# A change to a kernel

A Trainium2 kernel in raw Bass for eight cores. Each change is traced through the code before it is run; then its result is given, and at the end why.

## The inputs

From the reference program:

~~~python
D_MODEL = 1024
BATCH = 32
SEQ = 2048
DEPTH = 1
MIX_W = D_MODEL
POOL_W = (3 * D_MODEL) // 8
SSM_W = (3 * D_MODEL) // 8
ATT_W = D_MODEL - POOL_W - SSM_W
IN_W = 2 * MIX_W
POOL_WINDOWS = (2, 4, 8, 16)
POOL_GROUPS = len(POOL_WINDOWS)
POOL_GW = POOL_W // POOL_GROUPS
SSM_GROUP = 16
SSM_NG = SSM_W // SSM_GROUP
SSM_N = 64
DT_MIN = 1e-3
DT_MAX = 1e-1
N_MEM = 256
MEM_HEADS = 4
MEM_HD = ATT_W // MEM_HEADS
EPS = 1e-6
def setup_inputs(seed: int = 0) -> dict:
    key = jax.random.key(seed)
    ks = jax.random.split(key, 20)
    f32 = jnp.float32
    nrm = lambda k, shape, s: jax.random.normal(k, shape, f32) * s
    n_idx = jnp.arange(SSM_N, dtype=f32)
    a_re = -0.5 + nrm(ks[5], (DEPTH, SSM_NG, SSM_N), 1e-2)
    a_im = math.pi * n_idx[None, None, :] + nrm(ks[6], (DEPTH, SSM_NG, SSM_N), 1e-2)
    log_dt = jax.random.uniform(ks[7], (DEPTH, SSM_NG), f32, math.log(DT_MIN), math.log(DT_MAX))
    return {
        "x": nrm(ks[0], (BATCH, SEQ, D_MODEL), 1.0),
        "mem": nrm(ks[1], (BATCH, N_MEM, D_MODEL), 1.0),
        "g_pre": 1.0 + nrm(ks[2], (DEPTH, D_MODEL), 0.02),
        "w_in": nrm(ks[3], (DEPTH, D_MODEL, IN_W), D_MODEL ** -0.5),
        "w_pool": nrm(ks[4], (DEPTH, POOL_GROUPS, POOL_GW, POOL_GW), POOL_GW ** -0.5),
        "pool_scale": 1.0 + nrm(ks[8], (DEPTH, POOL_W), 0.02),
        "a_re": a_re,
        "a_im": a_im,
        "log_dt": log_dt,
        "b_re": nrm(ks[9], (DEPTH, SSM_NG, SSM_N, SSM_GROUP), (2 * SSM_GROUP) ** -0.5),
        "b_im": nrm(ks[10], (DEPTH, SSM_NG, SSM_N, SSM_GROUP), (2 * SSM_GROUP) ** -0.5),
        "c_re": nrm(ks[11], (DEPTH, SSM_NG, SSM_GROUP, SSM_N), (2 * SSM_N) ** -0.5),
        "c_im": nrm(ks[12], (DEPTH, SSM_NG, SSM_GROUP, SSM_N), (2 * SSM_N) ** -0.5),
        "d_skip": nrm(ks[13], (DEPTH, SSM_W), 1.0),
        "w_glu": nrm(ks[14], (DEPTH, SSM_W, 2 * SSM_W), SSM_W ** -0.5),
        "g_mem": 1.0 + nrm(ks[15], (DEPTH, D_MODEL), 0.02),
        "w_kv": nrm(ks[16], (DEPTH, D_MODEL, 2 * ATT_W), D_MODEL ** -0.5),
        "w_out": nrm(ks[17], (DEPTH, MIX_W, D_MODEL), MIX_W ** -0.5),
        "g_post": 1.0 + nrm(ks[18], (DEPTH, D_MODEL), 0.02),
    }
~~~

## The kernel

This version passes the check below. Parts that the changes do not touch are left out, as marked.

~~~python
import contextlib
import math
import numpy as np
import concourse.bass as bass
import concourse.mybir as mybir
from concourse.bass_utils import run_bass_kernel_spmd
F32 = mybir.dt.float32
BF16 = mybir.dt.bfloat16
AF = mybir.ActivationFunctionType
ALU = mybir.AluOpType
N_CORES = 8
D = 1024
# ... lines 13 to 18 left out
T = 1024
# ... lines 20 to 28 left out
    def v(self, dims=None, off=0, p0=0, np_=128):
        if dims is None:
            dims = [[1, self.n]]
        return bass.AP(self.tensor, self.off0 + p0 * self.pstep + off,
                       [[self.pstep, np_]] + [list(d) for d in dims])
class Sig:
    def __init__(self, nc, es, name, keys, unit=1):
        self.sem = es.enter_context(nc.semaphore(name))
        self.pos = {k: (i + 1) * unit for i, k in enumerate(keys)}
    def at(self, *key):
        return self.pos[key]
def build_nc(NB, L):
# ... lines 41 to 65 left out
    with contextlib.ExitStack() as es:
        def raw(name, n, dt):
            return es.enter_context(nc.sbuf_tensor(name, [128, n], dt))
        def sb(name, n, dt):
            return Area(raw(name, n, dt)[:])
        wi = sb("wi", 8 * 2048, BF16)
        wg = sb("wg", 3 * 768, BF16)
        wkv = sb("wkv", 8 * 512, BF16)
        W1 = [sb(f"W1{p}", 12 * 128, BF16) for p in "ri"]
        W3 = [sb(f"W3{p}", 12 * 128, BF16) for p in "ri"]
        Tg = sb("Tg", 24 * 128, BF16)
        cosT = sb("cosT", 12 * 129, F32)
        sinT = sb("sinT", 12 * 129, F32)
# ... lines 79 to 84 stand in the diff
        Vv = sb("Vv", 8 * 128, BF16)
        hT = sb("hT", 8 * 1024, BF16)
        xn = [sb(f"xn{k}", 1024, F32) for k in range(3)]
        hb = [sb(f"hb{k}", 1024, BF16) for k in range(2)]
        Um = sb("Um", 24 * 128, BF16)
        Ug = [sb(f"Ug{k}", 1024, BF16) for k in range(3)]
        Up = sb("Up", 3 * 1056, BF16)
# ... lines 92 to 102 left out
        late = raw("late", 11312, F32)
        lpos = [0]
        def carve(n, dt, reset=False):
# ... lines 106 to 108 left out
            c0 = lpos[0]
# ... lines 110 to 117 left out
        T1 = carve(2 * 4 * 129, F32)
        T2 = carve(516, F32)
        T3 = carve(516, F32)
# ... lines 121 to 123 left out
        sm = {k: carve(12, F32, k == "are") for k in ("are", "aim", "ldt", "dt", "ar", "ai", "c", "s", "t1", "t2",
# ... lines 125 to 131 left out
        tA, tB = Area(tAB.base[:, 0:864]), Area(tAB.base[:, 864:1728])
        Wr, Wi = carve(1536, F32), carve(1536, F32)
        CLr, CLi = carve(1728, F32), carve(1728, F32)
        identf = carve(128, F32)
# ... lines 136 to 138 left out
        Kb = Area(tAB.base.bitcast(BF16))
# ... lines 140 to 143 left out
        ps = es.enter_context(nc.psum_tensor("ps_all", [128, 4096], F32))
        tr = [Area(ps[:, 512 * k:512 * k + 512].bitcast(BF16)) for k in range(2)]
        pS = Area(ps[:, 0:1024])
        pA = Area(ps[:, 1024:2048])
        pB = Area(ps[:, 2048:3072])
        pX = Area(ps[:, 3072:4096])
        def sig(name, keys, unit=1):
            return Sig(nc, es, name, [k if isinstance(k, tuple) else (k,) for k in keys], unit)
        tn = range(N)
# ... lines 153 to 158 left out
        U = range(4)
        small_ld = sig("small_ld", range(5), 16)
        sm_ld = sig("sm_ld", range(3), 16)
        smb_ld = sig("smb_ld", range(4), 16)
        misc_ld = sig("misc_ld", range(4), 16)
        w_ld = [sig(f"w_stage{k}_ld", range(4), 16) for k in range(4)]
# ... lines 165 to 171 stand in the diff
        lam_arai = sig("lam_ar_ai", range(1))
        lam_trig = sig("lam_trig", range(4))
        w_cast = sig("w_cast", range(16))
# ... lines 175 to 179 left out
        Vones = sig("v_ones", range(1))
        wr_ready = sig("wr_ready", range(2))
        wtr = sig("w1_transposed", range(3))
        w1_cp = sig("w1_copied", range(3))
        cl_ready = sig("cl_ready", range(2))
# ... lines 185 to 191 stand in the diff
        fr_sq = sig("front_sq", fronts)
        fr_ms = sig("front_ms", fronts)
        fr_r = sig("front_rstd", fronts)
# ... lines 195 to 211 left out
        wedge = sig("window_edge", [(b, k) for b in range(NB) for k in range(3)])
        pdiff = sig("pool_diff", [(n, k) for n in tn for k in range(3)])
        pool_g = sig("pool_gated", [(n, k) for n in tn for k in range(3)])
# ... lines 215 to 223 stand in the diff
        ytr = sig("y_transposed", [(n, c) for n in tn for c in range(3)])
        yg_cp = sig("yg_copied", [(n, c) for n in tn for c in range(3)])
        glu_mm = sig("glu_matmul", [(n, u) for n in tn for u in range(6)])
        glu_t = sig("glu_tanh", [(n, u) for n in tn for u in range(6)])
        glu_m = sig("glu_mult", [(n, u) for n in tn for u in range(6)])
        ssm_g = sig("ssm_gated", [(n, u) for n in tn for u in range(6)])
        smm = sig("score_matmul", [(n, u, k) for n in tn for u in U for k in range(2)])
        pexp = sig("score_exp", [(n, u, k) for n in tn for u in U for k in range(2)])
# ... lines 232 to 248 left out
        def sync_program(e):
# ... lines 250 to 279 left out
            load(dsk, dskip_d, misc_ld, np_=16)
            load_front(("x", 0, 1))
            load_front(("x", 0, 2))
            for k in ("bre", "bim", "cre", "cim"):
                load(smb[k], sm_d[k], smb_ld)
            for j in range(3, 8):
# ... lines 286 to 299 stand in the diff
                    load_front(f)
                load_residual(n - 1, 0)
# ... lines 302 to 318 left out
        def scalar_program(e):
            def load_w(p):
                hf, dc = divmod(p, 8)
                e.dma_start(out=stage[p % 4].v(), in_=w_in_d[dc * 128:(dc + 1) * 128, hf * 1024:(hf + 1) * 1024]
                            ).then_inc(w_ld[p % 4].sem, 16)
            def cast_w(p):
                hf, dc = divmod(p, 8)
                e.wait_ge(w_ld[p % 4].sem, w_ld[p % 4].at(p // 4))
                m = 640 if hf == 0 else 1024
                e.activation(out=wi.v([[1, m]], off=dc * 2048 + hf * 1024), in_=stage[p % 4].v([[1, m]]), func=AF.Copy,
                             scale=small.v([[1, 1]], off=dc)).then_inc(w_cast.sem, 1)
            def square(front):
                q = fpos[front]
                e.wait_ge(x_ld[q % 3].sem, x_ld[q % 3].at(*front))
                if q > 0:
                    e.wait_ge(fr_sq.sem, fr_sq.at(*fronts[q - 1]))
                if q >= 3:
                    e.wait_ge(fr_h.sem, fr_h.at(*fronts[q - 3]))
                if q == 10:
                    e.wait_ge(kmm.sem, kmm.at(2))
                    e.wait_ge(w3_cp.sem, w3_cp.at(1))
                elif q > 10 and fronts[q - 1][2] == 7:
                    e.wait_ge(o_add.sem, o_add.at(fronts[q - 1][1] - 1, 7))
                unused = yaT if q < 10 else t1b
                e.activation(out=unused.v([[1, 1024]]), in_=xn[q % 3].v(), func=AF.Square,
                             accum_out=st_in.v([[1, 1]], off=4 * (q % 3))).then_inc(fr_sq.sem, 1)
            def hT_copy(n, j):
                e.wait_ge(fr_t.sem, fr_t.at("x", n, j))
                e.activation(out=hT.v([[1024, 8], [1, 128]], off=j * 128), in_=tr[j % 2].v([[128, 8], [1, 128]]),
                             func=AF.Copy).then_inc(hT_cp.sem, 1)
# ... lines 349 to 374 left out
            def den_inverse(n, u):
# ... lines 376 to 378 left out
                e.activation(out=ld.v(np_=64), in_=pX.v([[1, 512]], p0=64, np_=64), func=AF.Ln).then_inc(den.sem, 1)
# ... lines 380 to 391 left out
            def y_gelu(n, c):
# ... lines 393 to 395 left out
                e.activation(out=Um.v([[16, 8], [384, 8], [1, 16]], off=c * 128),
                             in_=pX.v([[128, 8], [16, 8], [1, 16]]), func=AF.Gelu_apprx_tanh).then_inc(gelu.sem, 1)
# ... lines 398 to 408 stand in the diff
                e.wait_ge(gmm.sem, gmm.at(n, k))
                if c == 6:
                    e.wait_ge(pvmm.sem, pvmm.at(n, 3))
                elif c == 7:
                    e.wait_ge(att_g.sem, att_g.at(n, 0))
                out = attg.v() if c >= 6 else Gt.v([[1, 1024]], off=c * 1024)
                e.activation(out=out, in_=(pA if k % 2 else pB).v(), func=AF.Silu).then_inc(gate.sem, 1)
            def kT_copy(b):
                e.wait_ge(kvmm.sem, kvmm.at(b, 0))
                e.activation(out=kT.v(), in_=pX.v([[1, 512]]), func=AF.Copy, scale=0.125).then_inc(kT_cp.sem, 1)
# ... lines 419 to 425 left out
            e.activation(out=sm["dt"].v(), in_=sm["ldt"].v(), func=AF.Exp).then_inc(lam_dt.sem, 1)
            e.wait_ge(lam_arai.sem, 1)
            e.activation(out=sm["mag"].v(), in_=sm["ar"].v(), func=AF.Exp).then_inc(lam_trig.sem, 1)
            e.activation(out=rQ.v(), in_=sm["ar"].v(), func=AF.Exp, scale=float(Q)).then_inc(lam_trig.sem, 1)
            e.activation(out=sm["s"].v(), in_=sm["ai"].v(), func=AF.Sin, scale=1.0 / 64).then_inc(lam_trig.sem, 1)
            e.activation(out=sm["c"].v(), in_=sm["ai"].v(), func=AF.Sin, scale=1.0 / 64,
                         bias=sm["hp"].v([[1, 1]])).then_inc(lam_trig.sem, 1)
            e.wait_ge(misc_ld.sem, misc_ld.at(3))
            e.activation(out=identb.v(), in_=identf.v(), func=AF.Copy).then_inc(ident_cp.sem, 1)
# ... lines 435 to 440 stand in the diff
                    e.activation(out=wi.v([[128, 3], [1, dims[1][1]]], off=dc * 2048 + 640 + o),
                                 in_=pX.v(dims, off=512 * (dc % 2) + off), func=AF.Copy,
                                 scale=small.v([[1, 1]], off=dc)).then_inc(fold_cp.sem, 1)
            for dc in range(8):
                cast_w(dc)
# ... lines 446 to 448 left out
                e.activation(out=wT[dc % 2].v(np_=96), in_=pA.v([[1, 512]], off=512 * (dc % 2), np_=96),
                             func=AF.Copy).then_inc(foldT_cp.sem, 1)
                e.wait_ge(w_cast.sem, w_cast.at(dc))
# ... lines 452 to 473 stand in the diff
            score_exp(0, 0, 1)
            den_inverse(0, 0)
# ... lines 476 to 491 left out
            for r in range(3):
                e.wait_ge(wtr.sem, wtr.at(r))
                for part in range(2):
                    ins = e.activation(out=W1[part].v([[1, 512]], off=512 * r), in_=pX.v([[1, 512]], off=512 * part),
                                       func=AF.Copy)
                ins.then_inc(w1_cp.sem, 1)
            e.wait_ge(cl_ready.sem, cl_ready.at(1))
# ... lines 499 to 509 stand in the diff
            yg_copy(0, 1)
            y_gelu(0, 2)
            yg_copy(0, 2)
            for n in range(1, N):
# ... lines 514 to 518 left out
                for j in range(8):
# ... lines 520 to 522 left out
                    if j + 3 < 8:
                        square(("x", n, j + 3))
                q_copy(n, 0)
                ug_copy(n, 0)
# ... lines 527 to 538 stand in the diff
                yg_copy(n, 0)
                pool_copy(n, 2)
# ... lines 541 to 558 left out
        def vector_program(e):
            cnt = [0]
# ... lines 561 to 573 left out
            def fill(out, val):
                e.memset(out, val).then_inc(vset.sem, 1)
                cnt[0] += 1
            def cp(out, a):
                if cnt[0]:
                    e.wait_ge(vset.sem, cnt[0])
                e.tensor_copy(out=out, in_=a).then_inc(vset.sem, 1)
                cnt[0] += 1
            t1, t2 = sm["t1"], sm["t2"]
            def cmul(outr, outi, ar_, ai_, br_, bi_, m1, m2):
                tt(m1, ar_, br_, ALU.mult)
                tt(m2, ai_, bi_, ALU.mult)
                tt(outr, m1, m2, ALU.subtract)
                tt(m1, ar_, bi_, ALU.mult)
                tt(m2, ai_, br_, ALU.mult)
                tt(outi, m1, m2, ALU.add)
            def csquare(cr, ci_):
                tt(t1.v(), cr.v(), cr.v(), ALU.mult)
                tt(t2.v(), ci_.v(), ci_.v(), ALU.mult)
                tt(ci_.v(), cr.v(), ci_.v(), ALU.mult)
                ts(ci_.v(), ci_.v(), 2.0, ALU.mult)
                tt(cr.v(), t1.v(), t2.v(), ALU.subtract)
            def h_scale(front):
                q = fpos[front]
                e.wait_ge(fr_r.sem, fr_r.at(*front))
                if q >= 2:
                    e.wait_ge(fr_t.sem, fr_t.at(*fronts[q - 2]))
                e.tensor_scalar(out=hb[q % 2].v(), in0=xn[q % 3].v(), scalar1=st_in.v([[1, 1]], off=4 * (q % 3) + 2),
                                scalar2=None, op0=ALU.mult).then_inc(fr_h.sem, 1)
            def u_copy(n, j):
                e.wait_ge(umm.sem, umm.at(n, j))
                e.tensor_copy(out=Um.v([[128, 24], [1, 16]], off=16 * j),
                              in_=pB.v([[16, 24], [1, 16]], off=512 * (j % 2))).then_inc(um_cp.sem, 1)
            def glu_mult(n, u):
                e.wait_ge(glu_t.sem, glu_t.at(n, u))
                if u > 0:
                    e.wait_ge(ssm_g.sem, ssm_g.at(n, u - 1))
                e.scalar_tensor_tensor(out=T3.v([[1, 512]]), in0=T2.v([[1, 512]]), scalar=1.0, in1=pX.v([[1, 512]]),
                                       op0=ALU.add, op1=ALU.mult).then_inc(glu_m.sem, 1)
            def carry_in(n, c):
                dst = T1.v([[516, 2], [129, 4], [1, 1]])
                if c > 0:
                    e.wait_ge(rout.sem, rout.at(n, c - 1, 7))
                elif n > 0:
                    e.wait_ge(rout.sem, rout.at(n - 1, 2, 7))
# ... lines 619 to 624 stand in the diff
                    e.tensor_copy(out=dst, in_=Hc.v([[12, 2], [1, 4], [1, 1]], off=4 * c)).then_inc(car_in.sem, 1)
            def rotate_in(n, c):
                d = [[128, 4], [1, 128]]
# ... lines 628 to 664 stand in the diff
                    if part == 1:
                        e.wait_ge(rout.sem, rout.at(n, c, 3))
                    e.tensor_tensor(out=T2.v(), in0=gr, in1=p, op=ALU.mult).then_inc(rout.sem, 1)
                    e.tensor_tensor(out=T3.v(), in0=gi, in1=q_, op=ALU.mult).then_inc(rout.sem, 1)
                    e.wait_ge(rout.sem, rout.at(n, c, 4 * part + 1))
                    e.tensor_tensor(out=Hs[c % 2].v([[128, 4], [1, 128]], off=512 * part), in0=T2.v(g), in1=T3.v(g),
                                    op=op).then_inc(rout.sem, 1)
                    e.tensor_tensor(out=Hc.v([[1, 4], [1, 1]], off=12 * part + 4 * c), in0=T2.v(one, off=128),
                                    in1=T3.v(one, off=128), op=op).then_inc(rout.sem, 1)
# ... lines 674 to 682 left out
            def att_scale(n, u):
                a, half = divmod(u, 2)
                e.wait_ge(den.sem, den.at(n, u, 2))
                if u == 0 and n > 0:
                    e.wait_ge(att_g.sem, att_g.at(n - 1, 1))
                for hh in range(2):
                    e.tensor_tensor(out=yaT.v([[1, 512]], off=1024 * a + 512 * half, p0=64 * hh, np_=64),
                                    in0=pX.v([[1, 512]], off=512 * hh, p0=64 * hh, np_=64),
                                    in1=ld.v(p0=64 * hh, np_=64), op=ALU.mult).then_inc(ya.sem, 1)
            def window_sum(n, k):
# ... lines 693 to 697 left out
                for h, (p0, np_, w) in enumerate(((0, 96, WINDOWS[k]), (96, 32, 16))):
                    e.tensor_tensor_scan(out=SS[k % 2].v([[1, 1040]], p0=p0, np_=np_),
                                         data0=Up.v([[1, 1040]], off=k * 1056 + 16, p0=p0, np_=np_),
                                         data1=Up.v([[1, 1040]], off=k * 1056 + 16 - w, p0=p0, np_=np_), initial=0.0,
# ... lines 702 to 711 left out
            def mem_copy(b):
                for j in range(2):
                    e.wait_ge(fr_t.sem, fr_t.at("m", b, j))
                    e.tensor_tensor(out=Um.v([[256, 8], [1, 128]], off=j * 128), in0=tr[j].v([[128, 8], [1, 128]]),
                                    in1=small.v([[1, 8], [0, 128]], off=8), op=ALU.mult).then_inc(memT_cp.sem, 1)
            def V_copy(b):
                e.wait_ge(kvmm.sem, kvmm.at(b, 1))
                for hh in range(2):
                    for mc in range(2):
                        e.tensor_copy(out=Vv.v([[512, 2], [1, 64]], off=(2 * hh + mc) * 128 + 64 * hh),
                                      in_=pX.v([[128, 2], [1, 64]], off=512 + 256 * mc + 64 * hh)).then_inc(V_cp.sem, 1)
# ... lines 723 to 727 left out
            tt(sm["ar"].v(), sm["are"].v(), sm["dt"].v(), ALU.mult)
            tt(sm["ai"].v(), sm["aim"].v(), sm["dt"].v(), ALU.mult, lam_arai)
            fill(Lr.v(one_), 1.0)
# ... lines 731 to 747 stand in the diff
            tt(t2.v(), sm["aim"].v(), sm["aim"].v(), ALU.mult)
            tt(dn.v(), t1.v(), t2.v(), ALU.add)
            e.wait_ge(vset.sem, cnt[0])
            e.reciprocal(out=dn.v(), in_=dn.v()).then_inc(vset.sem, 1)
            cnt[0] += 1
            tt(t1.v(), lm1.v(), sm["are"].v(), ALU.mult)
            tt(t2.v(), lam_i, sm["aim"].v(), ALU.mult)
            tt(cr.v(), t1.v(), t2.v(), ALU.add)
            tt(cr.v(), cr.v(), dn.v(), ALU.mult)
            tt(t1.v(), lam_i, sm["are"].v(), ALU.mult)
# ... lines 758 to 783 stand in the diff
            def w1_tables(half):
                o = 6 * half
                er, ei = Er.v([[1, 6], [12, 8], [0, 16]], off=o), Ei.v([[1, 6], [12, 8], [0, 16]], off=o)
                br = smb["bre"].v([[16, 6], [0, 8], [1, 16]], off=16 * o)
                bi = smb["bim"].v([[16, 6], [0, 8], [1, 16]], off=16 * o)
                d = [[128, 6], [16, 8], [1, 16]]
                cmul(Wr.v(d, off=128 * o), Wi.v(d, off=128 * o), er, ei, br, bi, tA.v(d), tB.v(d))
                e.wait_ge(vset.sem, cnt[0])
                e.nop().then_inc(wr_ready.sem, 1)
            def cl_tables(half):
# ... lines 794 to 802 left out
                tt(tB.v(d), lr, cim, ALU.mult)
                e.wait_ge(vset.sem, cnt[0])
                e.scalar_tensor_tensor(out=CLi.v(d, off=144 * o), in0=tA.v(d), scalar=-1.0, in1=tB.v(d), op0=ALU.mult,
                                       op1=ALU.subtract).then_inc(vset.sem, 1)
                cnt[0] += 1
# ... lines 808 to 834 stand in the diff
                                in0=pX.v([[128, 8], [1, 16]], np_=16), in1=Dg.v([[16, 8], [1, 16]], off=128 * r, np_=16),
                                op=ALU.add).then_inc(k_cp.sem, 1)
                e.tensor_copy(out=Kb.v([[128, 8], [1, 112]], off=1024 * r + 16, np_=16),
                              in_=pX.v([[128, 8], [1, 112]], off=16, np_=16)).then_inc(k_cp.sem, 1)
            window_sum(0, 0)
            e.wait_ge(k_cp.sem, k_cp.at(5))
# ... lines 841 to 904 left out
        def gpsimd_program(e):
            def front_rstd(front):
                q = fpos[front]
                o = 4 * (q % 3)
                e.wait_ge(fr_sq.sem, fr_sq.at(*front))
                e.tensor_scalar(out=st_in.v([[1, 1]], off=o + 1), in0=st_in.v([[1, 1]], off=o), scalar1=1.0 / D,
                                scalar2=EPS, op0=ALU.mult, op1=ALU.add).then_inc(fr_ms.sem, 1)
                e.wait_ge(fr_ms.sem, fr_ms.at(*front))
                e.tensor_tensor(out=st_in.v([[1, 1]], off=o + 2), in0=st_in.v([[1, 1]], off=o + 1),
                                in1=small.v([[1, 1]], off=20), op=ALU.pow).then_inc(fr_r.sem, 1)
# ... lines 915 to 927 left out
            def residual(n, j):
                e.wait_ge(o_n.sem, o_n.at(n, j))
                e.wait_ge(xr_ld[j % 2].sem, xr_ld[j % 2].at(n, j))
                e.tensor_tensor(out=xr[j % 2].v(), in0=xr[j % 2].v(), in1=t1f.v(), op=ALU.add).then_inc(o_add.sem, 1)
# ... lines 932 to 942 left out
            def halo_move(n):
                e.wait_ge(pdiff.sem, pdiff.at(n, 2))
                if tiles[n + 1][1] == 0:
                    e.memset(Up.v([[1056, 3], [1, 16]], off=16), 0.0).then_inc(halo.sem, 1)
# ... lines 947 to 959 stand in the diff
            for j in range(3, 8):
                front_rstd(("x", 0, j))
            front_rstd(("m", 0, 0))
            front_rstd(("m", 0, 1))
            e.wait_ge(fold_cp.sem, fold_cp.at(15))
            e.memset(Up.v([[1056, 3], [1, 32]]), 0.0).then_inc(halo.sem, 1)
            def ahead(n):
                q = fpos["x", n, 7] + 1 if n > 0 else 10
                for k in range(3):
                    front_rstd(fronts[q + k])
            att_gate(0, 0)
# ... lines 971 to 977 stand in the diff
            for k in range(3):
                pool_gate(0, k)
# ... lines 980 to 1008 left out
        def tensor_program(e):
            def transposes(front):
                q = fpos[front]
                kind, n, j = front
                e.wait_ge(fr_h.sem, fr_h.at(*front))
                if kind == "x" and j >= 2:
                    e.wait_ge(hT_cp.sem, hT_cp.at(n, j - 2))
                elif kind == "m":
                    if n == 0:
                        e.wait_ge(ug_cp.sem, ug_cp.at(0, 2))
                    else:
                        e.wait_ge(yg_cp.sem, yg_cp.at(n * NT - 1, 2))
                elif n > 0 and tiles[n][1] == 0:
                    e.wait_ge(memT_cp.sem, memT_cp.at(tiles[n][0], j))
                elif n > 0:
                    e.wait_ge(yg_cp.sem, yg_cp.at(n - 1, 1 + j))
                for dc in range(8):
                    ins = e.transpose(tr[j % 2].v([[1, 128]], off=dc * 128), hb[q % 2].v([[1, 128]], off=dc * 128),
                                      identb.v())
                ins.then_inc(fr_t.sem, 1)
            def u_block(n, j):
                e.wait_ge(hT_cp.sem, hT_cp.at(n, j))
                if j >= 2:
                    e.wait_ge(um_cp.sem, um_cp.at(n, j - 2))
                elif n > 0:
                    e.wait_ge(gate.sem, gate.at(n - 1, 6))
                for dc in range(8):
                    ins = e.matmul(pB.v([[1, 384]], off=512 * (j % 2)), lhsT=hT.v([[1, 128]], off=dc * 1024 + j * 128),
                                   rhs=wi.v([[1, 384]], off=dc * 2048), start=dc == 0, stop=dc == 7)
                ins.then_inc(umm.sem, 1)
# ... lines 1039 to 1052 left out
            def proj_half(bank, col, h):
                for dc in range(8):
                    ins = e.matmul(bank.v([[1, 512]], off=512 * h), lhsT=wi.v([[1, 128]], off=dc * 2048 + col),
# ... lines 1056 to 1067 left out
            def u_transpose(n, c):
# ... lines 1069 to 1075 left out
                for k in range(8):
                    ins = e.transpose(tr[c % 2].v([[1, 128]], off=k * 128),
                                      Um.v([[1, 128]], off=(8 * c + k) * 128), identb.v())
                ins.then_inc(utr.sem, 1)
            def state_in(n, c):
                e.wait_ge(ug_cp.sem, ug_cp.at(n, c))
                if n == 0 and c == 0:
                    e.wait_ge(w1_cp.sem, w1_cp.at(2))
                    e.wait_ge(k_cp.sem, k_cp.at(5))
# ... lines 1085 to 1088 left out
                elif c == 1:
                    e.wait_ge(rin.sem, rin.at(n, 0, 4))
                else:
                    e.wait_ge(gelu.sem, gelu.at(n, 0))
                for pp in range(4):
                    for part in range(2):
                        for h in range(2):
                            p, g = 4 * c + pp, 8 * c + 2 * pp + h
                            ins = e.matmul(pX.v([[1, 128]], off=512 * part + 128 * pp, p0=64 * h, np_=64),
                                           lhsT=W1[part].v([[1, 64]], off=p * 128 + 64 * h),
                                           rhs=Ug[c].v([[1, 128]], off=(2 * pp + h) * 128), start=True, stop=True)
                ins.then_inc(xmm.sem, 1)
# ... lines 1101 to 1107 stand in the diff
                        e.wait_ge(ya.sem, ya.at(n, 3, 1))
                elif c == 1:
                    e.wait_ge(rin.sem, rin.at(n, 2, 4))
# ... lines 1111 to 1117 left out
                e.wait_ge(rout.sem, rout.at(n, c, 6))
                for pp in range(4):
                    for part in range(2):
                        for h in range(2):
                            ins = e.matmul(pX.v([[1, 128]], off=512 * h + 128 * pp),
                                           lhsT=Hs[c % 2].v([[1, 128]], off=512 * part + 128 * pp, p0=64 * h, np_=64),
                                           rhs=W3[part].v([[1, 128]], off=(4 * c + pp) * 128, p0=64 * h, np_=64),
                                           start=False, stop=part == 1 and pp == 3)
                ins.then_inc(ymm.sem, 1)
            def y_transpose(n, c):
# ... lines 1128 to 1133 stand in the diff
                    ins = e.transpose(tr[(c + 1) % 2].v([[1, 128]], off=j * 128),
                                      Um.v([[1, 128]], off=j * 384 + c * 128), identb.v())
                ins.then_inc(ytr.sem, 1)
            def scores(n, u, mc):
                a, half = divmod(u, 2)
# ... lines 1139 to 1146 left out
                else:
                    e.wait_ge(pexp.sem, pexp.at(n, u - (1 - mc), 1 - mc))
                for hh in range(2):
                    ins = e.matmul(pS.v([[1, 512]], off=512 * hh),
# ... lines 1151 to 1154 left out
            def values(n, u):
# ... lines 1156 to 1163 left out
                for hh in range(2):
                    for mc in range(2):
                        ins = e.matmul(pX.v([[1, 512]], off=512 * hh),
# ... lines 1167 to 1169 left out
            def pool_chunk(n, k, h):
# ... lines 1171 to 1178 left out
                ins = proj_half(pB if k == 1 else pA, 640 + 128 * k, h)
# ... lines 1180 to 1212 left out
            def memory_kv(b):
# ... lines 1214 to 1221 left out
                for a in range(2):
                    for dc in range(8):
                        ins = e.matmul(pX.v([[1, 256]], off=256 * a), lhsT=wkv.v([[1, 128]], off=dc * 512 + a * 128),
                                       rhs=Um.v([[1, 256]], off=dc * 256), start=dc == 0, stop=dc == 7)
                ins.then_inc(kvmm.sem, 1)
                for mc in range(2):
                    for dc in range(8):
                        ins = e.matmul(pX.v([[1, 256]], off=512 + 256 * mc),
# ... lines 1230 to 1232 left out
            def fold():
                e.wait_ge(misc_ld.sem, misc_ld.at(3))
                for dc in range(8):
# ... lines 1236 to 1238 left out
                    for gi in range(4):
                        ins = e.transpose(pA.v([[1, 128]], off=512 * (dc % 2) + 128 * gi, np_=96),
# ... lines 1241 to 1245 left out
            def fold_matmul(dc):
# ... lines 1247 to 1251 left out
                for gi in range(4):
                    ins = e.matmul(pX.v([[1, 96]], off=512 * (dc % 2) + 96 * gi),
                                   lhsT=wT[dc % 2].v([[1, 128]], off=128 * gi, np_=96),
                                   rhs=wps.v([[1, 96]], off=96 * gi, np_=96), start=True, stop=True)
                ins.then_inc(fold_mm.sem, 1)
            def state_tables():
                for r in range(3):
# ... lines 1259 to 1261 left out
                    else:
                        e.wait_ge(w1_cp.sem, w1_cp.at(r - 1))
                    for pp in range(4):
                        for part, W in enumerate((Wr, Wi)):
# ... lines 1266 to 1296 stand in the diff
            q_chunk(0, 1)
            u_transpose(0, 2)
            memory_kv(0)
# ... lines 1300 to 1427 left out
        for p0, p1, w in ((0, 96, WINDOWS[k]), (96, 128, 16)):
# ... lines 1429 to 1435 left out
    sm = lambda a: f(a.reshape(12, 128).T)
# ... lines 1437 to 1444 left out
def kernel(**inputs):
    x = np.asarray(inputs["x"], dtype=np.float32)
    mem = np.asarray(inputs["mem"], dtype=np.float32)
    B, L, _ = x.shape
# ... lines 1449 to 1462 left out
~~~

## The check

Each version is built for the chip and then run in the instruction-level simulator with its race detector on. The run must end, and the outputs must be finite and agree with the reference within bounds. A version can fail by a data race, a semaphore race, a deadlock, NaN or inf, wrong values, a read of memory that it has not written, or a refusal by the build. The simulator fills memory that was never written with NaN and refuses most reads of bytes that still belong to an earlier tile.

## Change 1, to the kernel above

~~~diff
--- before.py
+++ after.py
@@ -79,6 +79,7 @@
         rQ = sb("rQ", 12, F32)
         gpost = sb("gpost", 1024, F32)
         identb = sb("identb", 128, BF16)
+        shift = sb("shift", 240, BF16)
         ctab = sb("ctab", 48, F32)
         small = sb("small", 32, F32)
         kT = sb("kT", 2 * 256, BF16)
@@ -165,7 +166,9 @@
         wkv_ld = sig("wkv_ld", range(8), 16)
         wg_ld = sig("wg_ld", range(3), 16)
         wo_ld = sig("wo_ld", range(8), 16)
-        T_ld = sig("T_ld", range(8), 16)
+        tmm = sig("t_matmul", range(3))
+        t_cp = sig("t_copied", range(3))
+        shift_set = sig("shift_set", range(2))
         vset = sig("v_setup", range(1000))
         ident_cp = sig("ident_copied", range(1))
         lam_dt = sig("lam_dt", range(1))
@@ -185,7 +188,6 @@
         w3_cp = sig("w3_copied", range(2))
         kmm = sig("k_matmul", range(3))
         k_cp = sig("k_copied", range(6))
-        t_zero = sig("t_zero", range(1))
         up_zero = sig("up_zero", range(1))
         wo_scaled = sig("wo_scaled", range(3))
         x_ld = [sig(f"x{k}_ld", [f for q, f in enumerate(fronts) if q % 3 == k], 16) for k in range(3)]
@@ -215,9 +217,10 @@
         gmm = sig("gate_matmul", [(n, k) for n in tn for k in range(8)])
         gate = sig("gate_silu", [(n, k) for n in tn for k in range(8)])
         xmm = sig("state_in_matmul", [(n, c) for n in tn for c in range(3)])
-        car_in = sig("carry_in", [(n, c) for n in tn for c in range(3)])
+        car_in = sig("carry_in", [(n, c, k) for n in tn for c in range(3) for k in range(2)])
         rin = sig("rotate_in", [(n, c, k) for n in tn for c in range(3) for k in range(6)])
-        scan = sig("state_scan", [(n, c, k) for n in tn for c in range(3) for k in range(8)])
+        decay = sig("decay_rows", [(n, c) for n in tn for c in range(3)])
+        scan = sig("state_scan", [(n, c, k) for n in tn for c in range(3) for k in range(2)])
         rout = sig("rotate_out", [(n, c, k) for n in tn for c in range(3) for k in range(8)])
         ymm = sig("y_matmul", [(n, c) for n in tn for c in range(3)])
         gelu = sig("y_gelu", [(n, c) for n in tn for c in range(3)])
@@ -286,14 +289,8 @@
                 load_front(("x", 0, j))
             for f in fronts[8:13]:
                 load_front(f)
-            e.wait_ge(k_cp.sem, k_cp.at(5))
-            e.wait_ge(t_zero.sem, 1)
-            for j in range(8):
-                w = 128 - 16 * j
-                e.dma_start(out=Tg.v([[128, 24], [1, w]], off=16 * j, p0=16 * j, np_=16),
-                            in_=Kb.v([[128, 24], [1, w]], np_=16)).then_inc(T_ld.sem, 16)
             e.wait_ge(w3_cp.sem, w3_cp.at(1))
-            e.wait_ge(T_ld.sem, T_ld.at(7))
+            e.wait_ge(t_cp.sem, t_cp.at(2))
             for n in range(1, N):
                 q0 = fpos["x", n, 0] if tiles[n][1] else fpos["m", tiles[n][0], 0]
                 for f in fronts[q0 + 3:fpos["x", n, 7] + 1]:
@@ -398,11 +395,18 @@
             def yg_copy(n, c):
                 e.wait_ge(ytr.sem, ytr.at(n, c))
                 e.activation(out=Ug[c].v(), in_=tr[(c + 1) % 2].v(), func=AF.Copy).then_inc(yg_cp.sem, 1)
+            def decay_rows(n, c):
+                if c > 0:
+                    e.wait_ge(rout.sem, rout.at(n, c - 1, 7))
+                elif n > 0:
+                    e.wait_ge(ssm_g.sem, ssm_g.at(n - 1, 5))
+                e.activation(out=T3.v([[129, 4], [1, 128]], off=1), in_=rQ.v([[1, 4], [0, 128]], off=4 * c),
+                             func=AF.Copy).then_inc(decay.sem, 1)
             def pool_copy(n, k):
                 e.wait_ge(pmm.sem, pmm.at(n, k))
                 if k == 0:
                     e.wait_ge(halo.sem, halo.at(n))
-                e.activation(out=Up.v([[1, 8], [8, 128]], off=k * 1056 + 32), in_=(pB if k == 1 else pA).v(),
+                e.activation(out=Up.v([[1, 1024]], off=k * 1056 + 32), in_=(pB if k == 1 else pA).v([[1, 128], [128, 8]]),
                              func=AF.Copy).then_inc(pool_cp.sem, 1)
             def gate_silu(n, k):
                 c = GATES[k]
@@ -435,6 +439,8 @@
             e.wait_ge(small_ld.sem, small_ld.at(4))
             for j in range(3):
                 square(("x", 0, j))
+            hT_copy(0, 0)
+            hT_copy(0, 1)
             def fold_copy(dc):
                 e.wait_ge(fold_mm.sem, fold_mm.at(dc))
                 for gi0, o, off, dims in ((0, 0, 0, [[96, 3], [1, 96]]), (3, 96, 288, [[32, 3], [1, 32]])):
@@ -452,22 +458,25 @@
                 load_w(dc + 4)
                 if dc > 0:
                     fold_copy(dc - 1)
+                if 2 <= dc <= 4:
+                    square(("x", 0, dc + 1))
             fold_copy(7)
-            for j in range(8):
-                hT_copy(0, j)
-                if j + 3 < 8:
-                    square(("x", 0, j + 3))
-                cast_w(8 + j)
+            for j in range(2, 10):
+                if j < 8:
+                    hT_copy(0, j)
                 if j < 4:
-                    e.wait_ge(w_cast.sem, w_cast.at(8 + j))
-                    load_w(12 + j)
+                    square(("x", 0, j + 4))
+                elif j >= 8:
+                    square(("m", 0, j - 8))
+                cast_w(6 + j)
+                if j < 6:
+                    e.wait_ge(w_cast.sem, w_cast.at(6 + j))
+                    load_w(10 + j)
             q_copy(0, 0)
             ug_copy(0, 0)
             ug_copy(0, 1)
             q_copy(0, 1)
             ug_copy(0, 2)
-            square(("m", 0, 0))
-            square(("m", 0, 1))
             kT_copy(0)
             score_exp(0, 0, 0)
             pool_copy(0, 0)
@@ -499,11 +508,17 @@
             for part, C in enumerate((CLr, CLi)):
                 e.activation(out=W3[part].v([[128, 12], [1, 128]]), in_=C.v([[144, 12], [1, 128]], off=16),
                              func=AF.Copy).then_inc(w3_cp.sem, 1)
+            for r in range(3):
+                e.wait_ge(tmm.sem, tmm.at(r))
+                e.activation(out=Tg.v([[1, 1024]], off=1024 * r), in_=pS.v(), func=AF.Copy).then_inc(t_cp.sem, 1)
+            decay_rows(0, 0)
             gate_silu(0, 5)
+            decay_rows(0, 1)
             if N > 1:
                 square_ahead(0)
             gate_silu(0, 6)
             y_gelu(0, 0)
+            decay_rows(0, 2)
             gate_silu(0, 7)
             yg_copy(0, 0)
             y_gelu(0, 1)
@@ -527,12 +542,16 @@
                 ug_copy(n, 1)
                 q_copy(n, 1)
                 ug_copy(n, 2)
+                decay_rows(n, 0)
                 for u in U:
                     score_exp(n, u, 0)
                     out_square(n - 1, 2 * u)
                     score_exp(n, u, 1)
                     den_inverse(n, u)
                     out_square(n - 1, 2 * u + 1)
+                    if u == 1:
+                        decay_rows(n, 1)
+                decay_rows(n, 2)
                 y_gelu(n, 0)
                 pool_copy(n, 0)
                 pool_copy(n, 1)
@@ -619,6 +638,7 @@
                 else:
                     e.wait_ge(w3_cp.sem, w3_cp.at(1))
                     e.wait_ge(kmm.sem, kmm.at(2))
+                e.memset(T3.v([[129, 4], [1, 1]]), 0.0).then_inc(car_in.sem, 1)
                 if tiles[n][1] == 0:
                     e.memset(dst, 0.0).then_inc(car_in.sem, 1)
                 else:
@@ -628,37 +648,35 @@
                 g = [[129, 4], [1, 128]]
                 xre, xim = pX.v(d), pX.v(d, off=512)
                 cs, sn = cosT.v(g, off=516 * c + 1), sinT.v(g, off=516 * c + 1)
-                a, b_ = T2.v(d), T3.v(d)
+                a, re, im = T2.v(d), T1.v(g, off=1), T1.v(g, off=517)
                 e.wait_ge(xmm.sem, xmm.at(n, c))
                 if c == 0 and n > 0:
                     e.wait_ge(ssm_g.sem, ssm_g.at(n - 1, 5))
                 if c > 0:
                     e.wait_ge(rout.sem, rout.at(n, c - 1, 7))
+                e.tensor_tensor(out=re, in0=xim, in1=sn, op=ALU.mult).then_inc(rin.sem, 1)
                 e.tensor_tensor(out=a, in0=xre, in1=cs, op=ALU.mult).then_inc(rin.sem, 1)
-                e.tensor_tensor(out=b_, in0=xim, in1=sn, op=ALU.mult).then_inc(rin.sem, 1)
                 e.wait_ge(rin.sem, rin.at(n, c, 1))
-                e.tensor_tensor(out=T1.v(g, off=1), in0=a, in1=b_, op=ALU.add).then_inc(rin.sem, 1)
+                e.tensor_tensor(out=re, in0=a, in1=re, op=ALU.add).then_inc(rin.sem, 1)
+                e.tensor_tensor(out=im, in0=xre, in1=sn, op=ALU.mult).then_inc(rin.sem, 1)
                 e.wait_ge(rin.sem, rin.at(n, c, 2))
                 e.tensor_tensor(out=a, in0=xim, in1=cs, op=ALU.mult).then_inc(rin.sem, 1)
-                e.tensor_tensor(out=b_, in0=xre, in1=sn, op=ALU.mult).then_inc(rin.sem, 1)
                 e.wait_ge(rin.sem, rin.at(n, c, 4))
-                e.tensor_tensor(out=T1.v(g, off=517), in0=a, in1=b_, op=ALU.subtract).then_inc(rin.sem, 1)
+                e.tensor_tensor(out=im, in0=a, in1=im, op=ALU.subtract).then_inc(rin.sem, 1)
             def scans(n, c):
                 e.wait_ge(rin.sem, rin.at(n, c, 5))
-                e.wait_ge(car_in.sem, car_in.at(n, c))
+                e.wait_ge(car_in.sem, car_in.at(n, c, 1))
+                e.wait_ge(decay.sem, decay.at(n, c))
                 for part in range(2):
-                    for pp in range(4):
-                        o = 516 * part + 129 * pp
-                        e.tensor_tensor_scan(out=T1.v([[1, 128]], off=o + 1),
-                                             data0=rQ.v([[0, 128]], off=4 * c + pp), data1=T1.v([[1, 128]], off=o + 1),
-                                             initial=T1.v([[1, 1]], off=o), op0=ALU.mult,
-                                             op1=ALU.add).then_inc(scan.sem, 1)
+                    g = T1.v([[1, 516]], off=516 * part)
+                    e.tensor_tensor_scan(out=g, data0=T3.v(), data1=g, initial=0.0, op0=ALU.mult,
+                                         op1=ALU.add).then_inc(scan.sem, 1)
             def rotate_out(n, c):
                 gr, gi = T1.v([[1, 516]]), T1.v([[1, 516]], off=516)
                 cs, sn = cosT.v([[1, 516]], off=516 * c), sinT.v([[1, 516]], off=516 * c)
                 g = [[129, 4], [1, 128]]
                 one = [[129, 4], [1, 1]]
-                e.wait_ge(scan.sem, scan.at(n, c, 7))
+                e.wait_ge(scan.sem, scan.at(n, c, 1))
                 if c == 2:
                     e.wait_ge(ymm.sem, ymm.at(n, 0))
                 for part, (p, q_, op) in enumerate(((cs, sn, ALU.subtract), (sn, cs, ALU.add))):
@@ -731,17 +749,43 @@
             fill(Li.v(one_), 0.0)
             e.wait_ge(misc_ld.sem, misc_ld.at(3))
             tt(wps.v(np_=96), wps.v(np_=96), psc.v(np_=96), ALU.mult, wps_ready)
+            h_scale(("x", 0, 0))
+            h_scale(("x", 0, 1))
             e.wait_ge(lam_trig.sem, 4)
             for _ in range(6):
                 csquare(sm["c"], sm["s"])
             tt(lam_r, sm["mag"].v(), sm["c"].v(), ALU.mult)
             tt(lam_i, sm["mag"].v(), sm["s"].v(), ALU.mult)
-            e.wait_ge(vset.sem, cnt[0])
-            h_scale(("x", 0, 0))
-            h_scale(("x", 0, 1))
-            for k in range(2, 9):
+            for _ in range(3):
+                csquare(sm["c"], sm["s"])
+            h_scale(("x", 0, 2))
+            h_scale(("x", 0, 3))
+            pr, pi_ = sm["pwr"], sm["pwi"]
+            cp(pr.v(), sm["c"].v())
+            cp(pi_.v(), sm["s"].v())
+            fill(cosT.v([[129, 12], [1, 1]]), 1.0)
+            fill(sinT.v([[129, 12], [1, 1]]), 0.0)
+            def double_tables(m):
+                w = min(m, 129 - m)
+                prb, pib = pr.v([[1, 12], [0, w]]), pi_.v([[1, 12], [0, w]])
+                c0, s0 = cosT.v([[129, 12], [1, w]]), sinT.v([[129, 12], [1, w]])
+                c1, s1 = cosT.v([[129, 12], [1, w]], off=m), sinT.v([[129, 12], [1, w]], off=m)
+                cmul(c1, s1, c0, s0, prb, pib, tA.v([[w, 12], [1, w]]), tB.v([[w, 12], [1, w]]))
+                if m < 128:
+                    csquare(pr, pi_)
+            def powers(k):
                 cmul(Lr.v(one_, off=k * F), Li.v(one_, off=k * F), Lr.v(one_, off=(k - 1) * F),
                      Li.v(one_, off=(k - 1) * F), lam_r, lam_i, t1.v(), t2.v())
+            for j in range(8):
+                u_copy(0, j)
+                if j + 4 < 8:
+                    h_scale(("x", 0, j + 4))
+                elif j < 6:
+                    h_scale(("m", 0, j - 4))
+                if j < 7:
+                    powers(2 + j)
+                if j < 4:
+                    double_tables(1 << j)
             lm1, dn, cr, ci_ = sm["ai"], sm["dt"], sm["cr"], sm["ci"]
             ts(lm1.v(), lam_r, -1.0, ALU.add)
             tt(t1.v(), sm["are"].v(), sm["are"].v(), ALU.mult)
@@ -758,26 +802,10 @@
             tt(t2.v(), lm1.v(), sm["aim"].v(), ALU.mult)
             tt(ci_.v(), t1.v(), t2.v(), ALU.subtract)
             tt(ci_.v(), ci_.v(), dn.v(), ALU.mult)
-            for _ in range(3):
-                csquare(sm["c"], sm["s"])
-            pr, pi_ = sm["pwr"], sm["pwi"]
-            cp(pr.v(), sm["c"].v())
-            cp(pi_.v(), sm["s"].v())
-            fill(cosT.v([[129, 12], [1, 1]]), 1.0)
-            fill(sinT.v([[129, 12], [1, 1]]), 0.0)
-            m = 1
-            while m <= 128:
-                w = min(m, 129 - m)
-                prb, pib = pr.v([[1, 12], [0, w]]), pi_.v([[1, 12], [0, w]])
-                c0, s0 = cosT.v([[129, 12], [1, w]]), sinT.v([[129, 12], [1, w]])
-                c1, s1 = cosT.v([[129, 12], [1, w]], off=m), sinT.v([[129, 12], [1, w]], off=m)
-                cmul(c1, s1, c0, s0, prb, pib, tA.v([[w, 12], [1, w]]), tB.v([[w, 12], [1, w]]))
-                if m < 128:
-                    csquare(pr, pi_)
-                m *= 2
             for j in range(8):
                 cp(Rr.v(one_, off=j * F), Lr.v(one_, off=(7 - j) * F))
                 cp(Ri.v(one_, off=j * F), Li.v(one_, off=(7 - j) * F))
+            mem_copy(0)
             d8 = [[12, 8], [1, 12]]
             b8 = [[0, 8], [1, 12]]
             cmul(Er.v(d8), Ei.v(d8), Rr.v(d8), Ri.v(d8), cr.v(b8), ci_.v(b8), e1.v(d8), e2.v(d8))
@@ -808,27 +836,22 @@
                 e.wait_ge(vset.sem, cnt[0])
                 e.nop().then_inc(cl_ready.sem, 1)
             e.wait_ge(smb_ld.sem, smb_ld.at(3))
-            for j in range(8):
-                if j + 2 < 8:
-                    h_scale(("x", 0, j + 2))
-                if j == 0:
-                    w1_tables(0)
-                elif j == 1:
-                    w1_tables(1)
-                if j >= 1:
-                    u_copy(0, j - 1)
-            u_copy(0, 7)
-            h_scale(("m", 0, 0))
-            h_scale(("m", 0, 1))
+            e.wait_ge(Vones.sem, 1)
+            w1_tables(0)
+            V_copy(0)
+            w1_tables(1)
+            double_tables(16)
             cl_tables(0)
-            mem_copy(0)
+            att_scale(0, 0)
             cl_tables(1)
-            e.wait_ge(Vones.sem, 1)
-            V_copy(0)
+            att_scale(0, 1)
+            double_tables(32)
+            att_scale(0, 2)
+            double_tables(64)
+            att_scale(0, 3)
+            double_tables(128)
             d16 = [[16, 24], [1, 16]]
             tt(Dg.v(d16, np_=16), identf.v([[0, 24], [1, 16]], np_=16), dsk.v([[1, 24], [0, 16]], np_=16), ALU.mult)
-            for u in U:
-                att_scale(0, u)
             for r in range(3):
                 e.wait_ge(kmm.sem, kmm.at(r))
                 e.tensor_tensor(out=Kb.v([[128, 8], [1, 16]], off=1024 * r, np_=16),
@@ -947,13 +970,16 @@
                 else:
                     e.tensor_copy(out=Up.v([[1056, 3], [1, 16]], off=16),
                                   in_=Up.v([[1056, 3], [1, 16]], off=1040)).then_inc(halo.sem, 1)
+            e.memset(Vv.v(), 1.0).then_inc(Vones.sem, 1)
+            e.memset(shift.v(), 0.0).then_inc(shift_set.sem, 1)
+            for j in range(3):
+                front_rstd(("x", 0, j))
+            e.wait_ge(shift_set.sem, 1)
+            e.tensor_copy(out=shift.v([[1, 16]], off=112, np_=16), in_=identf.v([[1, 16]], np_=16)).then_inc(
+                shift_set.sem, 1)
             for dc in range(8):
                 e.dma_start(out=wkv.v([[1, 512]], off=dc * 512), in_=w_kv_d[dc * 128:(dc + 1) * 128, :]).then_inc(
                     wkv_ld.sem, 16)
-            e.memset(Vv.v(), 1.0).then_inc(Vones.sem, 1)
-            e.memset(Tg.v(), 0.0).then_inc(t_zero.sem, 1)
-            for j in range(3):
-                front_rstd(("x", 0, j))
             for c in range(3):
                 e.dma_start(out=wg.v([[1, 768]], off=c * 768), in_=w_glu_d[c * 128:(c + 1) * 128, :]).then_inc(
                     wg_ld.sem, 16)
@@ -971,7 +997,7 @@
             att_gate(0, 1)
             e.wait_ge(kmm.sem, kmm.at(2))
             e.wait_ge(w3_cp.sem, w3_cp.at(1))
-            e.wait_ge(T_ld.sem, T_ld.at(7))
+            e.wait_ge(t_cp.sem, t_cp.at(2))
             for c in range(8):
                 e.dma_start(out=wo.v([[1, 1024]], off=c * 1024), in_=w_out_d[c * 128:(c + 1) * 128, :]).then_inc(
                     wo_ld.sem, 16)
@@ -1101,7 +1127,7 @@
             def y_out(n, c):
                 if c == 0:
                     if n == 0:
-                        e.wait_ge(T_ld.sem, T_ld.at(7))
+                        e.wait_ge(t_cp.sem, t_cp.at(2))
                         e.wait_ge(w3_cp.sem, w3_cp.at(1))
                         e.wait_ge(rin.sem, rin.at(n, 1, 4))
                     else:
@@ -1128,6 +1154,8 @@
                 e.wait_ge(gelu.sem, gelu.at(n, c))
                 if c < 2:
                     e.wait_ge(pexp.sem, pexp.at(n, 3, 1))
+                    if n == 0:
+                        e.wait_ge(t_cp.sem, t_cp.at(2))
                 else:
                     e.wait_ge(yg_cp.sem, yg_cp.at(n, 0))
                 for j in range(8):
@@ -1266,31 +1294,48 @@
                             ins = e.transpose(pX.v([[1, 128]], off=512 * part + 128 * pp),
                                               W.v([[1, 128]], off=(4 * r + pp) * 128), identf.v())
                     ins.then_inc(wtr.sem, 1)
-                for r in range(3):
-                    if r == 0:
-                        e.wait_ge(cl_ready.sem, cl_ready.at(1))
-                        e.wait_ge(w1_cp.sem, w1_cp.at(2))
-                    else:
-                        e.wait_ge(k_cp.sem, k_cp.at(2 * r - 1))
-                    for pp in range(4):
-                        for h in range(2):
-                            p = 4 * r + pp
-                            o = pX.v([[1, 128]], off=512 * h + 128 * pp, np_=16)
-                            e.matmul(o, lhsT=Wr.v([[1, 16]], off=p * 128 + 112, p0=64 * h, np_=64),
-                                     rhs=CLr.v([[1, 128]], off=p * 144, p0=64 * h, np_=64), start=True, stop=False)
-                            ins = e.matmul(o, lhsT=Wi.v([[1, 16]], off=p * 128 + 112, p0=64 * h, np_=64),
-                                           rhs=CLi.v([[1, 128]], off=p * 144, p0=64 * h, np_=64), start=False,
-                                           stop=True)
-                    ins.then_inc(kmm.sem, 1)
+                for r in range(4):
+                    if r < 3:
+                        k_matrix(r)
+                    if r > 0:
+                        t_matrix(r - 1)
+            def k_matrix(r):
+                if r == 0:
+                    e.wait_ge(cl_ready.sem, cl_ready.at(1))
+                    e.wait_ge(w1_cp.sem, w1_cp.at(2))
+                else:
+                    e.wait_ge(k_cp.sem, k_cp.at(2 * r - 1))
+                for pp in range(4):
+                    for h in range(2):
+                        p = 4 * r + pp
+                        o = pX.v([[1, 128]], off=512 * h + 128 * pp, np_=16)
+                        e.matmul(o, lhsT=Wr.v([[1, 16]], off=p * 128 + 112, p0=64 * h, np_=64),
+                                 rhs=CLr.v([[1, 128]], off=p * 144, p0=64 * h, np_=64), start=True, stop=False)
+                        ins = e.matmul(o, lhsT=Wi.v([[1, 16]], off=p * 128 + 112, p0=64 * h, np_=64),
+                                       rhs=CLi.v([[1, 128]], off=p * 144, p0=64 * h, np_=64), start=False, stop=True)
+                ins.then_inc(kmm.sem, 1)
+            def t_matrix(r):
+                e.wait_ge(k_cp.sem, k_cp.at(2 * r + 1))
+                if r == 0:
+                    e.wait_ge(shift_set.sem, 2)
+                    e.wait_ge(pexp.sem, pexp.at(0, 3, 1))
+                else:
+                    e.wait_ge(t_cp.sem, t_cp.at(r - 1))
+                for half in range(2):
+                    for j in range(8):
+                        d = [[128, 4], [1, 128 - 16 * j]]
+                        ins = e.matmul(pS.v(d, off=512 * half + 16 * j), lhsT=shift.v([[1, 128]], off=112 - 16 * j, np_=16),
+                                       rhs=Kb.v(d, off=1024 * r + 512 * half, np_=16), start=j == 0, stop=j == 7)
+                ins.then_inc(tmm.sem, 1)
             e.wait_ge(ident_cp.sem, 1)
+            transposes(("x", 0, 0))
+            transposes(("x", 0, 1))
             fold()
+            e.wait_ge(w_cast.sem, w_cast.at(7))
             for j in range(8):
-                transposes(("x", 0, j))
-                if j == 1:
-                    e.wait_ge(w_cast.sem, w_cast.at(7))
-                if j >= 1:
-                    u_block(0, j - 1)
-            u_block(0, 7)
+                u_block(0, j)
+                if j + 2 < 8:
+                    transposes(("x", 0, j + 2))
             q_chunk(0, 0)
             u_transpose(0, 0)
             u_transpose(0, 1)
~~~

### Trace

1. Hunks in order.
- New SBUF tile `shift` [128,240] BF16.
- `T_ld`, `t_zero` removed; `tmm`, `t_cp`, `shift_set`, `decay` added; `car_in` has 2 counts per (n,c), `scan` has 2 instead of 8.
- Sync: eight Kb to Tg DMAs removed; `T_ld` waits become `t_cp.at(2)`.
- Scalar: `decay_rows` writes T3; `pool_copy` pattern turned round; x squares, hT copies and casts reordered; three Tg copies from pS.
- Vector: `carry_in` clears four T3 columns; `rotate_in` works in T1 and T2; two long scans; setup reordered.
- GpSimd: fills `shift`; wkv DMAs later.
- Tensor: `y_transpose` wait; `k_matrix`/`t_matrix`; x transposes before `fold()`.

2. `shift`. It is memset (`shift_set` 1), then after `e.wait_ge(shift_set.sem, 1)` columns 112..127 of partitions 0..15 get `identf`. No misc_ld wait stands in front. Is identf loaded? `front_rstd(("x",0,0))` waits `fr_sq`, which scalar raises only after its own `misc_ld.at(3)` wait (all four loads, 64). Ordered. t_matrix waits `shift_set` 2. The tile adds 480 bytes; the hidden tiles prevent forming the total.

3. Does t_matrix rebuild Tg? lhsT starts at 112-16j: j=0 covers 112..239, j=7 covers 0..127, inside 240. Output partition m is one-hot where 112-16j+m = 112+q, so m = 16j+q. Columns 16j.. receive Kb[q,0:128-16j], as the DMA did. j=0 is `start` over 4x128=512 fp32, one full bank and all partitions, so zeros are written and later adds meet set bits. The Trainium skill's PSUM page states this: first_mm overwrites, later matmuls add where the bit is set. One group per bank (half 0 bank 0, half 1 bank 1). BF16 operands, K=16: legal. Values are exact.

4. pS shares banks 0,1 with `tr`. t_matrix(0) waits `pexp.at(0,3,1)`, the last reader of tile 0 scores; r=1,2 wait `t_cp.at(r-1)`. `y_transpose(0,0)` now waits `t_cp.at(2)`; c=2 waits `yg_cp`, which follows. In later tiles the transposes of the memory fronts and of x fronts 0 and 1 wait `yg_cp` or `memT_cp`; the other x fronts wait `hT_cp`. Memory-front reads by mem_copy precede scores through kvmm. Banks are protected. k_matrix(r+1) precedes t_matrix(r) and waits only k_cp: no cycle there.

5. Kb lives in `tAB`, which double_tables uses as scratch. double_tables(16..128) all precede Dg and the k_cp writes on vector; each step waits vset. w=64 uses 768 of 864 entries. Could T1..T3 overlap Kb while t_matrix reads it? A hidden layout prevents a direct sum; decay_rows(0,0), which writes T3, comes after `tmm.at(2)`, when Kb has been read, but VectorE's own writes to T1, T2 and T3 are not traced here.

6. Setup order. Tensor does transposes x0, x1, then fold; scalar does squares x0..2, hT 0, 1, then casts. Vector issues h_scale x0, x1 before `lam_trig`, so scalar's hT waits are met. Square x3 (dc=2) needs fr_h x0, x4 needs x1, x5 (dc=4) needs x2; from tensor, vector h_scale x2 needs fr_t x0 only. No cycle with fold.

7. Loop, first trip: u_block(0,0), transposes x2 (hT_cp 0, fr_h x2). Vector j=0: u_copy(0,0), h_scale x4 needs fr_t x2 and square x4: met. Middle, j=4: h_scale m0 needs fr_t x6 and square m0, which scalar issues after hT_copy(0,7). That needs transposes x7, after u_block(0,5), which needs um_cp(0,3), done at j=3; fr_h x7 also at j=3. Last: m1 at j=5 needs square m1 at scalar j=9, needing fr_h x6: met. casts run 8..15, loads 12..15. powers 2..8 and doublings 1,2,4,8 then 16..128 are complete. No deadlock.

8. V_copy after w1_tables(0), with mem_copy earlier: kvmm needs memT_cp, already given. att_scale(0,0) before cl_tables(1) needs den(0,0,2), which needs scores and values, not cl_ready. Closes on printed lines.

9. pool_copy: output 8a+b reads a+128b; formerly the same pairs were visited in the other order. Equal.

10. rotate_in: 0 re=xim*sn, 1 a=xre*cs, wait 1, 2 re=a+re, 3 im=xre*sn, wait 2, 4 a=xim*cs, wait 4, 5 im=a-im. Signs match. pX reads are 0,1,3,4, so outside waits on `rin.at(n,c,4)` still cover them.

11. scans: T3 is 0 at columns 0,129,258,387 and rQ elsewhere, T1 holds the carry there. 0*state+carry restarts each row, so four chains in 516 elements match the old eight scans. All 516 columns are written first: car_in 1, rin 5, decay. rotate_out overwrites T3 only after `scan.at(n,c,1)`.

12. T3 ownership. decay_rows waits `rout(n,c-1,7)` or `ssm_g(n-1,5)`. rQ was written by scalar long before; vector's lam_trig wait feeds later scalar waits. The clear in carry_in(n,0), n>0, waits only `rout(n-1,2,7)`. Could glu's T3 (written at 0..511, read by the ssm gate) still be live? rotate_in(n,0) waits `ssm_g(n-1,5)`; if it, or another such wait, runs first, the clear is safe. The call order sits in left-out lines 841 to 904. An open point: a race if carry_in comes first and no other chain orders it.

13. decay_rows(n,1) after u==1 needs rout(n,0,7), and decay(n,2) needs rout(n,1,7). y_out(n,0) waits ya(n,3,1) and state_in(n,2) waits gelu(n,0), so chunk 2 scans come after all att_scale; decay(n,2) precedes y_gelu(n,0), consistent. Chunk 1 depends on hidden interleaving of att_scale and scans. For n=0, decay(0,1) needs only rout(0,0), decay(0,2) only rout(0,1): fine.

14. Weighing. Values, banks, table order and the setup chain all close. What remains rests on unseen call order: the carry_in clear against the ssm gate (race), then decay(n,1) (hang). No fault is established on the printed lines. The riskiest closed access is t_matrix on banks shared with tr, closed by `e.wait_ge(pexp.sem, pexp.at(0, 3, 1))` and the new `t_cp.at(2)` wait. The forecast is a pass, with a race as the main alternative.

Verdict before the run: it passes the check (chance of passing: 63 in 100).

### Result

The version failed with a data race.

~~~text
RaceCondition: Single-core race (core 0)
READ(late) without proper synchronization with prior op WRITE(late) which is DVE instruction #275, but this READ is only synchronized with DVE instructions through #274.
Prior Instruction I-2748 : DVE TensorTensor out=[dt.float32@late_set+10160:[[11312, 16], [1, 384]]] in=[dt.float32@late_set+10008:[[11312, 16], [0, 24], [1, 16]], dt.float32@late_set+10136:[[11312, 16], [1, 24], [0, 16]]] op=AluOpType.mult  update:S[v_setup]++1
Current Instruction I-2750 : DVE TensorTensor out=[dt.bfloat16@late_set+3504:[[22624, 16], [128, 8], [1, 16]]] in=[dt.float32@ps_all_set+3072:[[4096, 16], [128, 8], [1, 16]], dt.float32@late_set+10160:[[11312, 16], [1, 128]]] op=AluOpType.add  update:S[k_copied]++1
~~~

## Trying a fix

The READ is the add into `Kb` (I-2750, bf16 offset 3504), which takes `Dg` at `late` offset 10160 from the WRITE I-2748, DVE instruction #275. `tt` for `Dg` waits for the earlier setup counts, hence #274, but nothing waits for its own `v_setup` count: `e.wait_ge(kmm.sem, kmm.at(r))` leads back only to `cl_ready` and `w1_cp`. Before the change four `att_scale` calls stood between them, and the waits round `den` and `ya` likely carried the order; moving them ahead of `Dg` set the fault off. A repair can wait on `vset` after that `tt`; once before the loop serves all three adds. The new T3 clear in `carry_in` has a like gap for n > 0: its `rout` wait does not cover the `ssm_g` reads of T3 or, likely, `glu_mult`'s last write.

~~~diff
--- before.py
+++ after.py
@@ -636,4 +636,5 @@
                 elif n > 0:
                     e.wait_ge(rout.sem, rout.at(n - 1, 2, 7))
+                    e.wait_ge(ssm_g.sem, ssm_g.at(n - 1, 5))
                 else:
                     e.wait_ge(w3_cp.sem, w3_cp.at(1))
@@ -853,4 +854,5 @@
             d16 = [[16, 24], [1, 16]]
             tt(Dg.v(d16, np_=16), identf.v([[0, 24], [1, 16]], np_=16), dsk.v([[1, 24], [0, 16]], np_=16), ALU.mult)
+            e.wait_ge(vset.sem, cnt[0])
             for r in range(3):
                 e.wait_ge(kmm.sem, kmm.at(r))
~~~

`tt` raises `cnt[0]` with its increment, so the new wait covers #275 and every earlier setup write before the first add reads `Dg`; it waits on work already issued and cannot hang. The `ssm_g` wait could hang only if `carry_in(n, 0)` preceded the last `glu_mult` of tile n-1, an order in which that write would spoil the cleared columns anyway. A second race in the reordered setup or in the left-out call order remains the main risk. Chance of passing: 77 in 100.

The patched version passed the check.

The run bears out the wait after the `Dg` product: it cures the reported race, adding only a wait before the Kb loop. "leads back only to `cl_ready` and `w1_cp`" holds for the waits in `k_matrix(0)` itself, not for TensorE's earlier ones; `k_matrix(1)` and `k_matrix(2)` wait on `k_cp`. The first hunk guesses at the left-out call order, and no run tested it alone. If `carry_in` comes first, the `ssm_g` wait in `rotate_in` is redundant. The patched version was not run on a chip.

## Why change 1 failed

A VectorE instruction that reads what an earlier one wrote needs a wait that covers that write, or an explicit drain: the Trainium skill's VectorE page says that same-engine order does not make it safe. In the kernel before the change, likely the `ya` counts of the eight `att_scale` instructions reached `kmm` through TensorE's reuse of pX, in waits that are left out.

That page measured stale tails of a tile just written; here the first read takes columns 0 to 127 of 384, so harm on a chip is unclear.

The trace in hindsight. Step 5 named the place, "all precede Dg and the k_cp writes on vector; each step waits vset", and went no further. It did not ask which wait stood before the reader of Dg, a plain `e.tensor_tensor` outside the helpers. Step 8 checked that the moved `att_scale` calls had their inputs, not what their old position had ordered. Its "Closes on printed lines" is also false: most of the waits of `scores`, `values`, `den_inverse` and `memory_kv` stand in left-out lines. The printed loop shows `kmm` as the only wait there, and the printed waits of `k_matrix(0)` name nothing that follows the Dg write. That was enough to question the pair before the run.

Step 14's "No fault is established on the printed lines" is therefore false, and so is its statement that "the setup chain" closes: the Dg write and its reader belong to that chain.

Step 12's open question, the T3 clear against the ssm gate, stays open. The first run stopped at the Dg race, and the patched version puts an `ssm_g` wait in front of the clear, so neither run shows whether the clear would have raced without it.

To carry over. When instructions are moved out from between a write and a read on VectorE, find the wait that orders that pair afterwards; a reader issued outside the waiting helpers needs its own wait on the writer's semaphore, unless another chain of waits or an explicit drain still orders the pair.
